# A change to a kernel

A Trainium2 kernel in raw Bass. Each change is traced through the code before it is run; then its result is given, and at the end why.

## The inputs

From the reference program:

~~~python
D_MODEL = 1024
BATCH = 1
SEQ = 512
DEPTH = 1
N_MIXERS = 4
N_HEADS_PER_MIXER = 4
N_HEADS_TOTAL = N_MIXERS * N_HEADS_PER_MIXER
HEAD_DIM = D_MODEL // N_HEADS_TOTAL
GROUP_W = N_HEADS_PER_MIXER * HEAD_DIM
MIX_WIDTH = N_MIXERS * GROUP_W
PROJ_W = 12 * GROUP_W + N_HEADS_PER_MIXER
DIL_PATTERNS = ((128, 1), (512, 4), (2048, 16))
DIFF_DIM = HEAD_DIM // 2
MOBA_BLOCK = 256
MOBA_TOPK = 3
Q_BLOCK = 128
N_BUCKETS = 32
MAX_DISTANCE = 2048
N_BIAS_HEADS = 3 * N_HEADS_PER_MIXER
N_GROUPS = 4
EXPERTS_PER_GROUP = 8
N_EXPERTS = N_GROUPS * EXPERTS_PER_GROUP
TOP_K_INNER = 2
D_EXPERT = D_MODEL // 4
RMS_EPS = 1e-6
NEG_INF = -1e30
kernel_name = "hybrid_dilated_diff_moba_fox_hmoe"
_drawn_inputs = setup_inputs
def setup_inputs(seed: int = 0) -> dict:
    key = jax.random.key(seed)
    ks = jax.random.split(key, 21)
    f32 = jnp.float32
    def nrm(k, shape, scale):
        return jax.random.normal(k, shape, f32) * scale
    return {
        "x": nrm(ks[0], (BATCH, SEQ, D_MODEL), 1.0),
        "rel_bias": nrm(ks[1], (N_BUCKETS, N_BIAS_HEADS), 0.5),
        "ln1": 1.0 + nrm(ks[2], (DEPTH, D_MODEL), 0.02),
        "w_in": nrm(ks[3], (DEPTH, D_MODEL, PROJ_W), D_MODEL ** -0.5),
        "w_out": nrm(ks[4], (DEPTH, MIX_WIDTH, D_MODEL), MIX_WIDTH ** -0.5),
        "lam_q1": nrm(ks[5], (DEPTH, DIFF_DIM), 0.1),
        "lam_k1": nrm(ks[6], (DEPTH, DIFF_DIM), 0.1),
        "lam_q2": nrm(ks[7], (DEPTH, DIFF_DIM), 0.1),
        "lam_k2": nrm(ks[8], (DEPTH, DIFF_DIM), 0.1),
        "subln_g": 1.0 + nrm(ks[9], (DEPTH, HEAD_DIM), 0.02),
        "b_forget": 2.0 + nrm(ks[10], (DEPTH, N_HEADS_PER_MIXER), 0.1),
        "ln2": 1.0 + nrm(ks[11], (DEPTH, D_MODEL), 0.02),
        "w_group": nrm(ks[12], (DEPTH, D_MODEL, N_GROUPS), D_MODEL ** -0.5),
        "b_group": nrm(ks[13], (DEPTH, N_GROUPS), 0.01),
        "w_expert": nrm(ks[14], (DEPTH, D_MODEL, N_EXPERTS), D_MODEL ** -0.5),
        "b_expert": nrm(ks[15], (DEPTH, N_GROUPS, EXPERTS_PER_GROUP), 0.01),
        "w_gate": nrm(ks[16], (DEPTH, N_EXPERTS, D_MODEL, D_EXPERT), D_MODEL ** -0.5),
        "w_up": nrm(ks[17], (DEPTH, N_EXPERTS, D_MODEL, D_EXPERT), D_MODEL ** -0.5),
        "w_down": nrm(ks[18], (DEPTH, N_EXPERTS, D_EXPERT, D_MODEL), D_EXPERT ** -0.5),
        "ln_f": 1.0 + nrm(ks[19], (D_MODEL,), 0.02),
    }
def setup_inputs(seed=0):
    import zlib
    import numpy as np
    out = dict(_drawn_inputs(seed))
    spreads = {}
    factors = {'lam_q2': 4.813,
     'lam_k2': 5.969,
     'subln_g': 3.496,
     'b_forget': 25.424,
     'b_group': 27.539,
     'b_expert': 7.411,
     'ln_f': 8.024,
     'ln2': 2.823}
    for name, (base, spread) in spreads.items():
        noise = np.random.default_rng([zlib.crc32(name.encode()), seed]).standard_normal(out[name].shape)
        drawn = base * np.exp(spread * noise) if base else spread * noise
        out[name] = __import__('jax').numpy.asarray(drawn.astype(out[name].dtype))
    for name, factor in factors.items():
        out[name] = (out[name] * factor).astype(out[name].dtype)
    return out
~~~

## The kernel

This version passes the check below. Parts that the changes do not touch are left out, as marked.

~~~python
import math
from contextlib import ExitStack
import concourse.bass as bass
from concourse import mybir
ALU = mybir.AluOpType
ACT = mybir.ActivationFunctionType
AX = mybir.AxisListType
F32 = mybir.dt.float32
BF16 = mybir.dt.bfloat16
U32 = mybir.dt.uint32
I32 = mybir.dt.int32
P = 128
S = 512
D = 1024
NT = S // P
KC = D // P
HD = 64
H = 4
GW = H * HD
A, B, C, F = range(4)
# ... lines 21 to 23 left out
EPS = 1e-6
LAMBDA_INIT = 0.8 - 0.6 * math.exp(-0.3 * 0)
NG, EPG = 4, 8
# ... lines 27 to 32 stand in the diff
NSLOT = 12
def plan_front():
    def project(m, groups):
        return [("proj", m, g, s) for g in groups for s in range(KC)]
# ... lines 37 to 44 left out
    for n in range(n_units + 8):
        m, at = divmod(n, per_mixer)
# ... lines 47 to 57 left out
        if 0 <= i < NT:
            half = lambda z: [("out", i, z, s) for s in range(KC)]
# ... lines 60 to 88 left out
    last = NT - 1
# ... lines 90 to 92 left out
def uses(plan, kinds):
    at, first = 0, {}
# ... lines 95 to 101 left out
def hybrid_layer(nc, x, rel_bias, ln1, w_in, w_out, lam_q1, lam_k1, lam_q2, lam_k2, subln_g, b_forget,
# ... lines 103 to 109 left out
    t_of, parts = {}, []
# ... lines 111 to 114 left out
    with ExitStack() as ctx:
        def sb(name, shape, dt=F32):
            return ctx.enter_context(nc.sbuf_tensor(name, shape, dt))
        def sem(name):
            return ctx.enter_context(nc.semaphore(name))
        bank = {b: ctx.enter_context(nc.psum_tensor(f"bank_{b}", [P, 512], F32))
                for b in ("P0", "P1", "S0", "S1", "T0", "T1", "O0", "O1")}
        pbank = [bank["P0"], bank["P1"]]
        sbank = [bank["S0"], bank["S1"]]
# ... lines 124 to 126 left out
        ring_flat = sb("ring", [P, NSLOT * SLOT + zcols])
        ring = ring_flat[:, 0:NSLOT * SLOT].rearrange("p (a b) -> p a b", a=NSLOT)
        fv = ring_flat[:, (NSLOT - 1) * SLOT:].rearrange("p (c n) -> p c n", c=KC)
        hT = sb("hT", [P, KC, S])
# ... lines 131 to 134 left out
        sc = sb("sc", [P, 4, S])
        pt = sb("pt", [P, 2, S])
        hrow = sb("hrow", [P, 2, D])
        junk = sb("junk", [P, D], BF16)
        sqh = sb("sqh", [P, GW])
        lnb = sb("lnb", [P, D])
        ident = sb("ident", [P, P])
        upto = sb("upto", [P, S])
        before = sb("before", [P, P])
# ... lines 144 to 150 stand in the diff
        subg = sb("subg", [P, HD])
        bf = sb("bf", [P, H])
        wr = sb("wr", [P, KC, NG + E])
        rb = sb("rb", [P, NG + E])
# ... lines 155 to 164 left out
        zt = sb("zt", [P, 4, NT * H])
        logit = sb("logit", [P, NT, NG + E])
        pick = sb("pick", [P, 4, E])
        picks = sb("picks", [P, NT, 4])
        oh = sb("oh", [P, NT, 2, E])
# ... lines 170 to 185 stand in the diff
        onehot_rows = sc[0:BUCKETS + 2, 0:2, :].rearrange("p a b -> p (a b)")[:, 0:SPAN]
        table_rows = sc[0:12, 2:4, :].rearrange("p a b -> p (a b)")[:, 0:SPAN]
        oT = vv[:, 0, :, :].rearrange("p i n -> p (i n)").rearrange("p (c t) -> p c t", c=KC)
        xres = qk[:, 0, :, :].rearrange("p (a b) s -> p a (b s)", a=2)
        spread = gb[:, 0, 0:2, :].rearrange("p a b -> p (a b)").bitcast(BF16)
        wout = ring[:, 0:4, :].rearrange("p a b -> p (a b)").rearrange("p (c n) -> p c n", c=KC)
        xg = qk[:, 1, :, :].rearrange("p (a b) s -> p a (b s)", a=2)
# ... lines 193 to 207 stand in the diff
        s_wout = [sem(f"s_wout{i}") for i in range(4)]
        s_strip = [sem(f"s_strip{m}") for m in range(3)]
        s_xres = [sem(f"s_xres{i}") for i in range(2)]
        s_tabout = sem("s_tabout")
        s_h2out = [sem(f"s_h2out{i}") for i in range(NT)]
        s_const, s_pool = sem("s_const"), sem("s_pool")
        s_lfused, s_zraw = sem("s_lfused"), sem("s_zraw")
        N_SMALL = 10
        s_sq, s_hrow = sem("s_sq"), sem("s_hrow")
        s_pfull, s_pempty = sem("s_pfull"), sem("s_pempty")
        s_tfull, s_tempty = sem("s_tfull"), sem("s_tempty")
        s_score, s_biased, s_exp, s_mix = map(sem, ("s_score", "s_biased", "s_exp", "s_mix"))
        s_pv, s_onorm = sem("s_pv"), sem("s_onorm")
# ... lines 221 to 236 stand in the diff
        s_sum, s_sq3, s_orow, s_out = map(sem, ("s_sum", "s_sq3", "s_orow", "s_out"))
        def landed(eng, item, n=1):
            eng.wait_ge(s_pempty, P_AT[item] + n)
# ... lines 240 to 251 left out
            for dst, src in expert_chunks(e, b)[0:2]:
                eng.dma_start(dst, src).then_inc(s_wgu[b], 16)
        def load_down(eng, e, b):
# ... lines 255 to 261 stand in the diff
            return bass.AP(table_d.tensor, m * H * SPAN, [[1, P], [SPAN, H], [1, S]])
        def falling(v):
            return v[:, :, ::-1]
# ... lines 265 to 268 left out
        def _(sp):
            for i in range(NT):
                sp.dma_start(xo[:, i, :], x[0, i * P:(i + 1) * P, :]).then_inc(s_xin[i], 16)
                if i == 0:
                    sp.dma_start(lnb[:], ln1.to_broadcast([P, D])).then_inc(s_ln1b, 16)
# ... lines 274 to 281 left out
            sp.wait_ge(s_hrow, NT)
            sp.dma_start(lnb[:], ln2.to_broadcast([P, D])).then_inc(s_ln2b, 16)
            for j in range(4):
# ... lines 285 to 290 stand in the diff
                sp.wait_ge(s_pfull, P_AT[("proj", m, g)] + 1)
                load_gate_up(sp, z, z + 2)
                load_down(sp, z, z + 2)
            sp.wait_ge(s_score, t_of[(16 * F - 1, 0)] + 1)
# ... lines 295 to 306 left out
                sp.dma_start(h2_d[i * P:(i + 1) * P, :], hrow[:, i % 2, :]).then_inc(s_h2out[i], 16)
            sp.wait_ge(s_pfull, P_AT[("slot", NT - 1)] + 1)
            sp.dma_start(lnfb, ln_f.rearrange("(a n) -> a n", a=1).to_broadcast([P, D])).then_inc(s_lnfb, 16)
# ... lines 310 to 329 stand in the diff
            sp.wait_ge(s_out, 16 * NT)
        @block.gpsimd
        def _(pool):
# ... lines 333 to 336 left out
                made += 1
            pool.iota(iota_e[:], [[1, E]], base=0, channel_multiplier=0,
# ... lines 339 to 347 stand in the diff
                    (upto, ALU.is_ge, 0.0, 0, 1, -1), (before, ALU.is_gt, 0.0, 0, 1, -1),
                    (future, ALU.is_ge, NEG, P - 1, -1, -1)):
                pool.affine_select(out=tile[:], in_=tile[:], compare_op=op, fill=fill, base=base,
                                   pattern=[[step, tile.shape[1]]], channel_multiplier=cm).then_inc(s_const, 1)
            roots = [0]
            def inverse_root(dst, src, scale):
# ... lines 354 to 356 left out
                pool.tensor_scalar(tmp, src, scale, EPS, ALU.mult, ALU.add).then_inc(s_root, 1)
                pool.wait_ge(s_root, roots[0])
                return pool.tensor_tensor(dst, tmp, power[:, 0:n], ALU.pow)
            for item in plan:
                kind = item[0]
                if kind == "ln1":
# ... lines 363 to 368 stand in the diff
                    inverse_root(rs[:, 1, i:i + 1], ms[:, 1, i:i + 1], 1.0).then_inc(s_rs2, 1)
# ... lines 370 to 406 stand in the diff
        @block.scalar
        def _(act):
# ... lines 409 to 414 left out
            for item in plan:
                kind = item[0]
                if kind == "hT" and item[1] == NT - 1:
                    for z, v in enumerate((lam_q1, lam_k1, lam_q2, lam_k2)):
                        act.dma_start(lamv[:, z, :], v.to_broadcast([P, HD // 2])).then_inc(s_small, 16)
                    act.dma_start(subg[:], subln_g.to_broadcast([P, HD])).then_inc(s_small, 16)
                    act.dma_start(bf[:], b_forget.to_broadcast([P, H])).then_inc(s_small, 16)
# ... lines 422 to 460 left out
                elif kind == "z":
                    act.wait_ge(s_zin, 1)
                    act.activation(zt[:, 1, :], zt[:, 0, :], ACT.Abs).then_inc(s_zabs, 1)
                    act.wait_ge(s_zabs, 1)
                    act.activation(zt[:, 2, :], zt[:, 1, :], ACT.Exp, scale=-1.0).then_inc(s_zexp, 1)
                    act.wait_ge(s_zexp, 1)
                    act.activation(zt[:, 3, :], zt[:, 2, :], ACT.Ln, bias=1.0).then_inc(s_zln, 1)
                elif kind == "oT":
                    i = item[1]
                    for z in range(2):
                        k = T_AT[item] + z
                        if i and not z:
                            act.wait_ge(s_pfull, P_AT[("out", i - 1, 1)] + 1)
# ... lines 474 to 479 stand in the diff
                    act.activation(junk[:], xo[:, i, :], ACT.Square, scale=1.0 / 32,
                                   accum_out=ms[:, 1, i:i + 1]).then_inc(s_sq2, 1)
                elif kind == "weights":
                    i = item[1]
                    act.wait_ge(s_pick, i + 1)
                    act.activation(gexp[:, i, :], logit[:, i, 0:NG], ACT.Exp, bias=picks[:, i, 3:4],
# ... lines 486 to 511 stand in the diff
                for j in range(2):
                    pair_steps(it, j, False, False)
            for j in range(2):
                pair_steps(E // 4 - 1, j, False, True)
            act.wait_ge(s_crowd, 1)
            with act.register("act_crowd") as r:
                act.reg_load(r, crowd[0:1, 0:1])
                with act.If(act.snap(r) > CAP):
                    with act.Fori(0, E, 1) as e:
                        for a in range(FT):
                            act.wait_ge(s_dgu, FT * e + (a + 1))
                            act.activation(dense_act[:, a, :], pbank[0][:], ACT.Silu).then_inc(s_dsilu, 1)
# ... lines 524 to 530 left out
        def _(pe):
            def open_p(k):
                if k >= 2:
                    pe.wait_ge(s_pempty, k - 1)
# ... lines 535 to 539 left out
            def turn8(item, src):
                for z in range(2):
                    k = T_AT[item] + z
                    t = open_t(k)
                    for c in range(4):
                        last = pe.transpose(t[:, c * P:(c + 1) * P], src[:, (4 * z + c) * P:(4 * z + c + 1) * P], ident[:])
                    last.then_inc(s_tfull, 1)
            for item in plan:
                kind = item[0]
                if kind == "table":
                    pe.wait_ge(s_const, 8)
                    pe.wait_ge(s_tabin, 48)
                    k = P_AT[item]
                    for z, (a, b) in enumerate(((0, 512), (512, SPAN))):
                        pe.matmul(open_p(k + z)[0:12, 0:b - a], relb[:], onehot_rows[:, a:b],
                                  start=True, stop=True).then_inc(s_pfull, 1)
                elif kind == "hT":
# ... lines 557 to 559 left out
                elif kind == "proj":
# ... lines 561 to 569 left out
                    if g < 4:
                        last = pe.matmul(o[:], w[:, step, (g % 2) * P:(g % 2 + 1) * P], hT[:, step, :],
                                         start=(step == 0), stop=(step == KC - 1))
                    elif m == F:
                        last = pe.matmul(o[:, 0:GW + H], hT[:, step, (g - 4) * P:(g - 3) * P], fv[:, step, :],
                                         start=(step == 0), stop=(step == KC - 1))
                    else:
                        i, c0 = divmod(2 * step, KC)
                        t0 = (2 * (g - 4) + i) * P
                        for c in (c0, c0 + 1):
                            last = pe.matmul(o[:, i * GW:(i + 1) * GW], hT[:, c, t0:t0 + P], w[:, c, :],
# ... lines 581 to 583 left out
                elif kind == "cb":
                    h = item[1]
                    o = open_p(P_AT[item])
                    for i in range(NT):
                        pe.wait_ge(s_lf, NT * h + i + 1)
                        last = pe.matmul(o[:, i * P:S], lfb_view(i), upto[:, 0:S - i * P],
# ... lines 590 to 593 left out
                elif kind == "score":
# ... lines 595 to 600 left out
                    for s in range(2 if m == B else 1):
# ... lines 602 to 605 left out
                        r0 = (h % 2) * HD + s * kd
                        q = qk[r0:r0 + kd, m % 2, h // 2, i * P:(i + 1) * P]
                        k = qk[r0:r0 + kd, m % 2, 2 + h // 2, 0:nk]
                        last = pe.matmul(sbank[t % 2][:, 0:nk], q, k, start=True, stop=(m != F))
                        if m == F:
                            last = pe.matmul(sbank[t % 2][:, i * P:nk], ident[:], future[:], start=False, stop=True)
                        last.then_inc(s_score, 1)
                elif kind == "turn":
# ... lines 614 to 622 left out
                    for b in range(i + 1):
                        last = pe.transpose(o[:, b * P:(b + 1) * P], sc[:, t % 4, b * P:(b + 1) * P], ident[:])
                    last.then_inc(s_tfull, 1)
                elif kind == "pv":
# ... lines 627 to 634 left out
                    for b in range(i + 1):
                        last = pe.matmul(o[:, h * HD:(h + 1) * HD], pt[:, n % 2, b * P:(b + 1) * P],
# ... lines 637 to 642 left out
                elif kind == "out":
# ... lines 644 to 651 left out
                    last = pe.matmul(o[:], oT[:, c, :], wout[:, c, z * 512:(z + 1) * 512],
# ... lines 653 to 659 left out
                elif kind == "route":
# ... lines 661 to 663 left out
                    for c in range(KC):
                        last = pe.matmul(o[:, 0:NG + E], hT[:, c, i * P:(i + 1) * P], wr[:, c, :],
                                         start=(c == 0), stop=(c == KC - 1))
                    last.then_inc(s_pfull, 1)
                elif kind in ("rank", "count"):
                    i = item[1] if kind == "rank" else NT
                    o = open_p(P_AT[item])
                    pe.wait_ge(s_pick, min(i, NT - 1) + 1)
                    for z in range(min(i, NT - 1) + 1):
                        own = kind == "rank" and z == i
                        last = pe.matmul(o[:, 0:E], before[:] if own else upto[:, P:2 * P], mem[:, z, :],
                                         start=(z == 0), stop=(z == min(i, NT - 1)))
                    last.then_inc(s_pfull, 1)
                elif kind == "slot":
                    i = item[1]
# ... lines 679 to 685 stand in the diff
                for z in range(2):
                    if not first:
                        pe.wait_ge(s_mx, 2 * q + (z - 1))
                    for c in range(4):
                        last = pe.transpose(tbank[z][:, c * P:(c + 1) * P],
                                            xg[:, j, (4 * z + c) * P:(4 * z + c + 1) * P], ident[:])
# ... lines 692 to 729 stand in the diff
            turn_rows(0, 0, True)
            for j in range(2):
                pair_steps(0, j, True, False)
            with pe.Fori(1, E // 4 - 1, 1) as it:
# ... lines 734 to 737 left out
            pe.wait_ge(s_crowd, 1)
            with pe.register("pe_crowd") as r:
                pe.reg_load(r, crowd[0:1, 0:1])
                with pe.If(pe.snap(r) > CAP):
                    pe.wait_ge(s_yd, PAIRS)
                    pe.wait_ge(s_ya, PAIRS)
                    with pe.Fori(0, E, 1) as e:
                        pe.wait_ge(s_dw, 48 * e + 48)
                        pe.wait_ge(s_dcur, e + 1)
# ... lines 747 to 755 stand in the diff
                        for i in range(NT):
                            for half in range(2):
                                n = 2 * i + half
                                if n >= 2:
                                    pe.wait_ge(s_dacc, 2 * NT * e + (n - 1))
                                for a in range(FT):
                                    last = pe.matmul(obank[half][:], dense_hid[:, a, i * P:(i + 1) * P],
                                                     down(0)[:, a, half * 512:(half + 1) * 512],
                                                     start=(a == 0), stop=(a == FT - 1))
                                last.then_inc(s_dy, 1)
        @block.vector
        def _(dve):
            steps = [0]
            def link(ins):
                steps[0] += 1
                ins.then_inc(s_dve, 1)
                dve.wait_ge(s_dve, steps[0])
            def permuted(row):
                return row.rearrange("p (c j) -> p j c", c=KC)
            def normalise(dst, src, r):
                return dve.scalar_tensor_tensor(out=permuted(dst), in0=src.rearrange("p (j c) -> p j c", c=KC),
                                                scalar=r, in1=lnb[:].rearrange("p (j c) -> p j c", c=KC),
                                                op0=ALU.mult, op1=ALU.mult)
            def take(k):
                dve.wait_ge(s_pfull, k + 1)
                return pbank[k % 2]
# ... lines 782 to 788 stand in the diff
            def combine_weights(i):
                w = lambda c: tw[:, i, c:c + 1]
                dve.wait_ge(s_gexp, 2 * i + 2)
                link(dve.reciprocal(w(0), gsc[:, i, 0:1]))
                link(dve.tensor_scalar(w(1), gsc[:, i, 1:2], 1.0, None, ALU.add))
                link(dve.reciprocal(w(2), w(1)))
                link(dve.tensor_tensor(w(3), w(0), w(2), ALU.mult))
                link(dve.tensor_tensor(w(4), w(3), gsc[:, i, 1:2], ALU.mult))
# ... lines 797 to 816 stand in the diff
                    for z, (a, b) in enumerate(((0, 512), (512, SPAN))):
                        o = take(P_AT[item] + z)
                        dve.tensor_copy(table_rows[:, a:b], o[0:12, 0:b - a]).then_inc(s_pempty, 1)
                elif kind == "ln1":
# ... lines 821 to 823 left out
                    if i >= 2:
                        dve.wait_ge(s_tfull, T_AT[("hT", i - 2)] + 2)
# ... lines 826 to 941 left out
                elif kind == "route":
                    i = item[1]
                    o = take(P_AT[item])
                    dve.tensor_tensor(logit[:, i, :], o[:, 0:NG + E], rb[:], ALU.add).then_inc(s_pempty, 1)
                    landed(dve, item)
                elif kind == "pick":
# ... lines 948 to 953 left out
                    link(dve.tensor_tensor(pick[:, 0, :].rearrange("p (g e) -> p g e", g=NG),
                                           e.rearrange("p (g e) -> p g e", g=NG),
                                           pick[:, 3, 0:NG].unsqueeze(2).to_broadcast([P, NG, EPG]), ALU.add))
                    first_max(pick[:, 0, :], E, v1, oh[:, i, 0, :], i)
                    link(dve.scalar_tensor_tensor(out=pick[:, 0, :], in0=oh[:, i, 0, :], scalar=2 * NEG,
# ... lines 959 to 964 stand in the diff
                    dve.tensor_copy(rank[:, i, :], o[:, 0:E]).then_inc(s_pempty, 1)
                    dve.wait_ge(s_pempty, P_AT[item] + 1)
                    link(dve.scalar_tensor_tensor(out=rankm[:], in0=rank[:, i, :], scalar=1.0, in1=mem[:, i, :],
                                                  op0=ALU.add, op1=ALU.mult))
                    if i:
                        dve.wait_ge(s_pfull, P_AT[("slot", i - 1)] + 1)
                    dve.tensor_tensor(spread.rearrange("p (e s) -> p e s", e=E),
                                      rankm[:].unsqueeze(2).to_broadcast([P, E, CAP]),
                                      iota_s[:].unsqueeze(1).to_broadcast([P, E, CAP]), ALU.is_equal).then_inc(s_spread, 1)
# ... lines 974 to 989 stand in the diff
                    landed(dve, item)
                    dve.tensor_copy(crowd[:], busiest[:]).then_inc(s_crowd, 1)
                elif kind == "weights" and item[1] < NT - 1:
# ... lines 993 to 1006 stand in the diff
                if not first:
                    dve.wait_ge(s_yst[j], 16 * it)
                dve.tensor_copy(yrow[:, j, 0:512], (pbank, obank)[j][0][:]).then_inc(s_yd, 1)
# ... lines 1010 to 1015 left out
            dve.wait_ge(s_crowd, 1)
            with dve.register("dve_crowd") as r:
                dve.reg_load(r, crowd[0:1, 0:1])
                with dve.If(dve.snap(r) > CAP):
                    with dve.Fori(0, E, 1) as e:
                        dve.tensor_copy(lcur[:], late[:, :, bass.ds(e, 1)].rearrange("p i e -> p (i e)")).then_inc(s_dcur, 1)
# ... lines 1022 to 1079 left out
~~~

## The check

Each version is built for the chip and then run in the instruction-level simulator with its race detector on. The run must end, and the outputs must be finite and agree with the reference within bounds. A version can fail by a data race, a semaphore race, a deadlock, NaN or inf, wrong values, a read of memory that it has not written, or a refusal by the build. The simulator fills memory that was never written with NaN and refuses most reads of bytes that still belong to an earlier tile.

## Change 1, to the kernel above

~~~diff
--- before.py
+++ after.py
@@ -27,6 +27,8 @@
 E = NG * EPG
 FE = D // 4
 FT = FE // P
+PLACE = 1000.0
+EMPTY = 4096.0
 CAP = 64
 PAIRS = E // 2
 SLOT = KC * GW
@@ -144,7 +146,7 @@
         future = sb("future", [P, P])
         iota_e = sb("iota_e", [P, E])
         iota_s = sb("iota_s", [P, CAP])
-        token = sb("token", [P, 2], BF16)
+        token = sb("token", [P, NT, 3], BF16)
         relb = sb("relb", [BUCKETS + 2, 12])
         lamv = sb("lamv", [P, 4, HD // 2])
         lams = sb("lams", [P, 8])
@@ -170,16 +172,14 @@
         mem = sb("mem", [P, NT, E])
         rank = sb("rank", [P, NT, E])
         rankm = sb("rankm", [P, E])
-        slotf = sb("slotf", [P, NT, 2 * PAIRS])
-        slott = sb("slott", [P, PAIRS])
+        slotf = sb("slotf", [P, NT, 3 * PAIRS])
+        slotn = sb("slotn", [P, 3, PAIRS])
         idx = sb("idx", [P, PAIRS], U32)
+        dest = sb("dest", [P, PAIRS], U32)
         gexp = sb("gexp", [P, NT, NG])
         gsc = sb("gsc", [P, NT, 4])
         tw = sb("tw", [P, NT, 12])
         comb = sb("comb", [P, NT, 2])
-        posf = sb("posf", [P, NT, 2])
-        pos = sb("pos", [P, NT * 2], U32)
-        late = sb("late", [P, NT, E])
         lcur = sb("lcur", [P, NT])
         busiest = sb("busiest", [P, 1])
         crowd = sb("crowd", [P, 1], I32)
@@ -193,15 +193,17 @@
         xgT = gb[:, 1, :, :].rearrange("p a b -> p (a b)").rearrange("p (c s) -> p c s", c=2 * KC)
         lnfb = gb[:, 0, 2:4, :].rearrange("p a b -> p (a b)")
         yrow = hrow
-        gate_act = sc[:, 0:2, 0:FT * CAP]
-        hid = sc[:, 2:4, 0:FT * CAP]
+        gate_act, hid, hidT = (sc[:, z, :].rearrange("p (j f) -> p j f", j=2) for z in range(3))
+        zeros = junk[:].bitcast(F32)
+        slott = zt[:].rearrange("p a b -> p (a b)")[:, 0:3 * PAIRS].rearrange("p (q z) -> p q z", z=3)
+        late = lamv
         ybuf = ring[:, 0:4, :].rearrange("p a b -> p (a b)").rearrange("p (i k n) -> p i k n", i=NT, k=2)
         orow = ring[:, 4:6, :].rearrange("p a b -> p (a b)").rearrange("p (i n) -> p i n", i=NT)
         dense_act = qk[:, 0, 0:2, :]
         dense_hid = qk[:, 0, 2:4, :]
         table_d = nc.dram_tensor("table_scratch", (12, SPAN), F32, kind="Internal").ap()
         h2_d = nc.dram_tensor("h2_scratch", (S, D), F32, kind="Internal").ap()
-        y_d = nc.dram_tensor("y_scratch", (E * CAP, D), F32, kind="Internal").ap()
+        y_d = nc.dram_tensor("y_scratch", (2 * S, D), F32, kind="Internal").ap()
         s_xin = [sem(f"s_xin{i}") for i in range(NT)]
         s_tabin, s_ln1b, s_small, s_ln2b, s_lnfb = map(sem, ("s_tabin", "s_ln1b", "s_small", "s_ln2b", "s_lnfb"))
         s_win = [sem(f"s_win{i}") for i in range(12)]
@@ -221,16 +223,17 @@
         s_lam, s_lamexp = sem("s_lam"), sem("s_lamexp")
         s_zin, s_zabs, s_zexp, s_zln, s_lf = map(sem, ("s_zin", "s_zabs", "s_zexp", "s_zln", "s_lf"))
         s_x2, s_sq2, s_h2 = map(sem, ("s_x2", "s_sq2", "s_h2"))
-        s_pick, s_gexp, s_spread, s_idx, s_pos, s_crowd = map(
-            sem, ("s_pick", "s_gexp", "s_spread", "s_idx", "s_pos", "s_crowd"))
+        s_pick, s_gexp, s_spread, s_idx, s_dest, s_crowd = map(
+            sem, ("s_pick", "s_gexp", "s_spread", "s_idx", "s_dest", "s_crowd"))
+        s_zeros, s_yzero, s_xzero = map(sem, ("s_zeros", "s_yzero", "s_xzero"))
         s_dve = sem("s_dve")
         s_rs1, s_rs2, s_rs3, s_osq, s_ors, s_root = map(sem, ("s_rs1", "s_rs2", "s_rs3", "s_osq", "s_ors", "s_root"))
         s_wgu = [sem(f"s_wgu{b}") for b in range(4)]
         s_wdn = [sem(f"s_wdn{b}") for b in range(4)]
         s_xg = [sem(f"s_xg{b}") for b in range(2)]
         s_yst = [sem(f"s_yst{b}") for b in range(2)]
-        s_mt, s_mx, s_gu, s_silu, s_hid, s_down, s_yd, s_ya = map(
-            sem, ("s_mt", "s_mx", "s_gu", "s_silu", "s_hid", "s_down", "s_yd", "s_ya"))
+        s_mt, s_mx, s_gu, s_silu, s_hid, s_turned, s_hidT, s_down, s_yd, s_ya = map(
+            sem, ("s_mt", "s_mx", "s_gu", "s_silu", "s_hid", "s_turned", "s_hidT", "s_down", "s_yd", "s_ya"))
         s_dw, s_dgu, s_dsilu, s_dhid, s_dy, s_dacc, s_dcur = map(
             sem, ("s_dw", "s_dgu", "s_dsilu", "s_dhid", "s_dy", "s_dacc", "s_dcur"))
         s_yg = [sem(f"s_yg{i}") for i in range(NT)]
@@ -255,7 +258,7 @@
             dst, src = expert_chunks(e, b)[2]
             eng.dma_start(dst, src).then_inc(s_wdn[b], 16)
         def gate_up(b):
-            return [ring[:, 3 * b + z, :].rearrange("p (c f) -> p c f", c=KC) for z in range(2)]
+            return ring[:, 3 * b:3 * b + 2, :].rearrange("p u (c f) -> p c u f", c=KC)
         def down(b):
             return ring[:, 3 * b + 2, :].rearrange("p (a n) -> p a n", a=FT)
         def strip(m):
@@ -285,6 +288,9 @@
                 sp.wait_ge(s_pfull, P_AT[("proj", j // 3, 2 * (j % 3) + 1)] + 1)
                 sp.dma_start(ring[:, j, :].rearrange("p (c n) -> p c n", c=2),
                              wout_d[:, 2 * j:2 * j + 2, :]).then_inc(s_wout[j], 16)
+            sp.wait_ge(s_zeros, 1)
+            sp.dma_start(y_d.rearrange("(p a) (h n) -> p (a h) n", p=P, h=2),
+                         zeros.unsqueeze(1).to_broadcast([P, 2 * 2 * S // P, D // 2])).then_inc(s_yzero, 16)
             sp.wait_ge(s_biased, t_of[(16 * B - 1, 0)] + 1)
             sp.dma_start(gb[:, 0], strip(C)).then_inc(s_strip[C], 16)
             for z, (m, g) in enumerate(((C, 5), (F, 7))):
@@ -310,20 +316,27 @@
             with sp.Fori(1, E // 4, 1) as it:
                 for pair in range(2):
                     for j in (2 * pair, 2 * pair + 1):
-                        sp.wait_ge(s_gu, 4 * it + (j - 3))
+                        sp.wait_ge(s_gu, 2 * it + (pair - 1))
                         load_gate_up(sp, 4 * it + j, (j + 2) % 4)
                     for j in (2 * pair, 2 * pair + 1):
-                        sp.wait_ge(s_down, 4 * it + (j - 3))
+                        sp.wait_ge(s_down, 2 * it + (pair - 1))
                         load_down(sp, 4 * it + j, (j + 2) % 4)
             sp.wait_ge(s_crowd, 1)
+            sp.wait_ge(s_down, PAIRS)
             with sp.register("sp_crowd") as r:
                 sp.reg_load(r, crowd[0:1, 0:1])
                 with sp.If(sp.snap(r) > CAP):
-                    sp.wait_ge(s_down, E)
                     with sp.Fori(0, E, 1) as e:
                         sp.wait_ge(s_dcur, e + 1)
                         for dst, src in expert_chunks(e, 0):
                             sp.dma_start(dst, src).then_inc(s_dw, 16)
+                    sp.wait_ge(s_dacc, 2 * NT * E)
+            for j in range(2):
+                sp.wait_ge(s_yst[j], 16 * (PAIRS // 2))
+            for i in range(NT):
+                for k in range(2):
+                    r0 = k * S + i * P
+                    sp.dma_start(ybuf[:, i, k], y_d[r0:r0 + P, :]).then_inc(s_yg[i], 16)
             for i in range(NT):
                 sp.wait_ge(s_orow, i + 1)
                 sp.dma_start(out[0, i * P:(i + 1) * P, :], orow[:, i, :]).then_inc(s_out, 16)
@@ -339,9 +352,9 @@
                       allow_small_or_imprecise_dtypes=True).then_inc(s_const, 1)
             pool.iota(iota_s[:], [[1, CAP]], base=1, channel_multiplier=0,
                       allow_small_or_imprecise_dtypes=True).then_inc(s_const, 1)
-            pool.iota(token[:, 0:1], [[0, 1]], base=0, channel_multiplier=1,
+            pool.iota(token[:, :, 0], [[0, NT]], base=0, channel_multiplier=1,
                       allow_small_or_imprecise_dtypes=True).then_inc(s_const, 1)
-            pool.memset(token[:, 1:2], 1.0).then_inc(s_const, 1)
+            pool.memset(token[:, :, 1], 1.0).then_inc(s_const, 1)
             pool.wait_ge(s_pool, made)
             for tile, op, fill, base, step, cm in (
                     (ident, ALU.not_equal, 1.0, 0, -1, 1),
@@ -363,6 +376,8 @@
                     i = item[1]
                     pool.wait_ge(s_sq, i + 1)
                     inverse_root(rs[:, 0, i:i + 1], ms[:, 0, i:i + 1], 1.0).then_inc(s_rs1, 1)
+                    if i == NT - 1:
+                        pool.memset(zeros, 0.0).then_inc(s_zeros, 1)
                 elif kind == "ln2":
                     i = item[1]
                     pool.wait_ge(s_sq2, i + 1)
@@ -370,37 +385,29 @@
                 elif kind == "onorm" and item[1] // 4 == B:
                     pool.wait_ge(s_osq, item[1] - 4 * B + 1)
                     inverse_root(onrm[:, 1, :], onrm[:, 0, :], 1.0 / HD).then_inc(s_ors, 1)
+            pool.wait_ge(s_score, len(parts))
+            pool.memset(xg, 0.0).then_inc(s_xzero, 1)
             def gather(pair):
                 pool.indirect_dma_start(out=xg[:, pair % 2], out_offset=None, in_=h2_d[:, :],
-                                        in_offset=bass.IndirectOffsetOnAxis(ap=idx[:, pair:pair + 1], axis=0)
-                                        ).then_inc(s_xg[pair % 2], 16)
+                                        in_offset=bass.IndirectOffsetOnAxis(ap=idx[:, pair:pair + 1], axis=0),
+                                        bounds_check=S - 1, oob_is_err=False).then_inc(s_xg[pair % 2], 16)
+            pool.wait_ge(s_xzero, 1)
             pool.wait_ge(s_idx, 1)
             for i in range(NT):
                 pool.wait_ge(s_h2out[i], 16)
             gather(0)
             gather(1)
+            pool.wait_ge(s_dest, 1)
+            pool.wait_ge(s_yzero, 16)
             for pair in range(PAIRS):
                 if pair + 2 < PAIRS:
                     pool.wait_ge(s_mt, 2 * pair + 2)
                     gather(pair + 2)
                 pool.wait_ge(s_yd, pair + 1)
                 pool.wait_ge(s_ya, pair + 1)
-                pool.dma_start(y_d[pair * P:(pair + 1) * P, :], yrow[:, pair % 2, :]).then_inc(s_yst[pair % 2], 16)
-            for j in range(2):
-                pool.wait_ge(s_yst[j], 16 * (PAIRS // 2))
-            pool.wait_ge(s_pos, 1)
-            pool.wait_ge(s_crowd, 1)
-            pool.wait_ge(s_down, E)
-            with pool.register("pool_crowd") as r:
-                pool.reg_load(r, crowd[0:1, 0:1])
-                with pool.If(pool.snap(r) > CAP):
-                    pool.wait_ge(s_dacc, 2 * NT * E)
-            for i in range(NT):
-                for k in range(2):
-                    n = 2 * i + k
-                    pool.indirect_dma_start(out=ybuf[:, i, k], out_offset=None, in_=y_d[:, :],
-                                            in_offset=bass.IndirectOffsetOnAxis(ap=pos[:, n:n + 1], axis=0)
-                                            ).then_inc(s_yg[i], 16)
+                pool.indirect_dma_start(out=y_d[:, :], in_=yrow[:, pair % 2, :], in_offset=None,
+                                        out_offset=bass.IndirectOffsetOnAxis(ap=dest[:, pair:pair + 1], axis=0),
+                                        bounds_check=2 * S - 1, oob_is_err=False).then_inc(s_yst[pair % 2], 16)
             for i in range(NT):
                 pool.wait_ge(s_sq3, i + 1)
                 inverse_root(rs[:, 2, i:i + 1], ms[:, 2, i:i + 1], 1.0).then_inc(s_rs3, 1)
@@ -474,6 +481,8 @@
                         copy_out(k, falling(oT[:, 4 * z:4 * z + 4, :]), tbank[k % 2][:].rearrange("p (c t) -> p c t", c=4))
                 elif kind == "ln2":
                     i = item[1]
+                    if i == 0:
+                        act.wait_ge(s_yzero, 16)
                     landed(act, ("out", i, 1))
                     if i:
                         act.wait_ge(s_sq2, i)
@@ -486,26 +495,22 @@
                                    accum_out=gsc[:, i, 0:1]).then_inc(s_gexp, 1)
                     act.activation(gsc[:, i, 1:2], picks[:, i, 1:2], ACT.Exp, scale=-1.0,
                                    bias=picks[:, i, 2:3]).then_inc(s_gexp, 1)
-            def rows_to_chunks(q, first, j):
+            def rows_to_chunks(q, j):
                 for z in range(2):
                     act.wait_ge(s_mt, 2 * q + (z + 1))
                     act.activation(xgT[:, 8 * j + 4 * z:8 * j + 4 * z + 4, :],
                                    tbank[z][:].rearrange("p (c t) -> p c t", c=4), ACT.Copy).then_inc(s_mx, 1)
             def pair_steps(it, j, first, last):
                 q = 2 * it + j
-                for z in range(2):
-                    e = 4 * it + (2 * j + z)
-                    act.wait_ge(s_gu, e + 1)
-                    act.activation(gate_act[:, z, :], sbank[z][:, 0:FT * CAP], ACT.Silu).then_inc(s_silu, 1)
+                act.wait_ge(s_gu, q + 1)
+                act.activation(gate_act[:, j, :], sbank[j][:, 0:FE], ACT.Silu).then_inc(s_silu, 1)
                 if not (last and j == 1):
-                    if not (first and j == 0):
-                        act.wait_ge(s_gu, 2 * q)
-                    rows_to_chunks(q + 1, first, (j + 1) % 2)
-                act.wait_ge(s_down, 2 * q + 2)
+                    rows_to_chunks(q + 1, (j + 1) % 2)
+                act.wait_ge(s_down, q + 1)
                 if not first:
                     act.wait_ge(s_yst[j], 16 * it)
                 act.activation(yrow[:, j, 512:1024], (pbank, obank)[j][1][:], ACT.Copy).then_inc(s_ya, 1)
-            rows_to_chunks(0, True, 0)
+            rows_to_chunks(0, 0)
             for j in range(2):
                 pair_steps(0, j, True, False)
             with act.Fori(1, E // 4 - 1, 1) as it:
@@ -679,7 +684,7 @@
                     o = open_p(P_AT[item])
                     pe.wait_ge(s_spread, i + 1)
                     for q in range(PAIRS):
-                        last = pe.matmul(o[:, 2 * q:2 * q + 2], spread[:, q * P:(q + 1) * P], token[:],
+                        last = pe.matmul(o[:, 3 * q:3 * q + 3], spread[:, q * P:(q + 1) * P], token[:, i, :],
                                          start=True, stop=True)
                     last.then_inc(s_pfull, 1)
             def turn_rows(q, j, first):
@@ -692,38 +697,40 @@
                     last.then_inc(s_mt, 1)
             def pair_steps(it, j, first, last_it):
                 q = 2 * it + j
+                half_of = lambda v, z: v[z * CAP:(z + 1) * CAP, :]
+                buffers = [(2 * j + z + 2) % 4 for z in range(2)]
                 pe.wait_ge(s_mx, 2 * q + 2)
-                for z in range(2):
-                    e = 4 * it + (2 * j + z)
-                    b = (2 * j + z + 2) % 4
+                for b in buffers:
                     pe.wait_ge(s_wgu[b], 32 * it + 32)
-                    if not (first and j == 0):
-                        pe.wait_ge(s_hid, 4 * it + (2 * j + z - 1))
-                    for u, w in enumerate(gate_up(b)):
-                        for a in range(FT):
-                            col = (u * FT + a) * CAP
-                            for c in range(KC):
-                                last = pe.matmul(sbank[z][:, col:col + CAP], w[:, c, a * P:(a + 1) * P],
-                                                 xgT[:, 8 * j + c, z * CAP:(z + 1) * CAP],
-                                                 start=(c == 0), stop=(c == KC - 1))
-                    last.then_inc(s_gu, 1)
+                if not first:
+                    pe.wait_ge(s_hidT, 2 * it + (j - 1))
+                for c in range(KC):
+                    for z, b in enumerate(buffers):
+                        last = pe.matmul(half_of(sbank[j], z), xgT[:, 8 * j + c, z * CAP:(z + 1) * CAP],
+                                         gate_up(b)[:, c, :, :], start=(c == 0), stop=(c == KC - 1))
+                last.then_inc(s_gu, 1)
                 if not (last_it and j == 1):
                     pe.wait_ge(s_xg[(j + 1) % 2], 16 * (it + j) + 16)
                     turn_rows(q + 1, (j + 1) % 2, False)
+                pe.wait_ge(s_hid, q + 1)
+                for a in range(FT):
+                    last = pe.transpose(sbank[j][:, a * P:(a + 1) * P], hid[:, j, a * P:(a + 1) * P], ident[:])
+                last.then_inc(s_turned, 1)
+                pe.wait_ge(s_hidT, q + 1)
+                for b in buffers:
+                    pe.wait_ge(s_wdn[b], 16 * it + 16)
+                if not first:
+                    pe.wait_ge(s_yd, 2 * it + (j - 1))
+                    pe.wait_ge(s_ya, 2 * it + (j - 1))
                 y = (pbank, obank)[j]
-                for z in range(2):
-                    b = (2 * j + z + 2) % 4
-                    pe.wait_ge(s_hid, 4 * it + (2 * j + z + 1))
-                    pe.wait_ge(s_wdn[b], 16 * it + 16)
-                    if not first and z == 0:
-                        pe.wait_ge(s_yd, 2 * it + (j - 1))
-                        pe.wait_ge(s_ya, 2 * it + (j - 1))
-                    for half in range(2):
-                        for a in range(FT):
-                            last = pe.matmul(y[half][z * CAP:(z + 1) * CAP, :], hid[:, z, a * CAP:(a + 1) * CAP],
+                for half in range(2):
+                    for a in range(FT):
+                        for z, b in enumerate(buffers):
+                            slots = slice(a * P + z * CAP, a * P + (z + 1) * CAP)
+                            last = pe.matmul(half_of(y[half], z), hidT[:, j, slots],
                                              down(b)[:, a, half * 512:(half + 1) * 512],
                                              start=(a == 0), stop=(a == FT - 1))
-                    last.then_inc(s_down, 1)
+                last.then_inc(s_down, 1)
             pe.wait_ge(s_tempty, T_N)
             pe.wait_ge(s_pempty, P_N)
             pe.wait_ge(s_xg[0], 16)
@@ -747,9 +754,9 @@
                         for a in range(FT):
                             if a:
                                 pe.wait_ge(s_dhid, FT * e + a)
-                            for u, w in enumerate(gate_up(0)):
+                            for u in range(2):
                                 for c in range(KC):
-                                    last = pe.matmul(pbank[u][:], w[:, c, a * P:(a + 1) * P], hT[:, c, :],
+                                    last = pe.matmul(pbank[u][:], gate_up(0)[:, c, u, a * P:(a + 1) * P], hT[:, c, :],
                                                      start=(c == 0), stop=(c == KC - 1))
                             last.then_inc(s_dgu, 1)
                         pe.wait_ge(s_dhid, FT * e + FT)
@@ -782,7 +789,7 @@
             def first_max(v, n, top, onehot, i):
                 link(dve.tensor_reduce(top, v, AX.X, ALU.max))
                 link(dve.tensor_scalar(pick[:, 1, 0:n], v, top, None, ALU.is_equal))
-                link(dve.scalar_tensor_tensor(out=pick[:, 2, 0:n], in0=pick[:, 1, 0:n], scalar=-1000.0,
+                link(dve.scalar_tensor_tensor(out=pick[:, 2, 0:n], in0=pick[:, 1, 0:n], scalar=-PLACE,
                                               in1=iota_e[:, 0:n], op0=ALU.mult, op1=ALU.add))
                 link(dve.tensor_reduce(picks[:, i, 0:1], pick[:, 2, 0:n], AX.X, ALU.min))
                 link(dve.tensor_scalar(onehot, pick[:, 2, 0:n], picks[:, i, 0:1], None, ALU.is_equal))
@@ -797,20 +804,13 @@
                 for k in range(2):
                     link(dve.tensor_tensor_reduce(pick[:, 1, :], oh[:, i, k, :], rank[:, i, :], 1.0, 0.0,
                                                   ALU.mult, ALU.add, w(5 + k)))
-                    link(dve.tensor_tensor_reduce(pick[:, 2, :], oh[:, i, k, :], iota_e[:], 1.0, 0.0,
-                                                  ALU.mult, ALU.add, w(7 + k)))
                 link(dve.tensor_scalar(tw[:, i, 9:11], tw[:, i, 5:7], float(CAP), None, ALU.is_lt))
                 link(dve.tensor_tensor(comb[:, i, :], tw[:, i, 3:5], tw[:, i, 9:11], ALU.mult))
-                link(dve.tensor_scalar(tw[:, i, 5:7], tw[:, i, 5:7], CAP - 1.0, None, ALU.min))
-                link(dve.scalar_tensor_tensor(out=posf[:, i, :], in0=tw[:, i, 7:9], scalar=float(CAP),
-                                              in1=tw[:, i, 5:7], op0=ALU.mult, op1=ALU.add))
                 link(dve.tensor_scalar(pick[:, 0, :], oh[:, i, 0, :], w(3), None, ALU.mult))
                 link(dve.scalar_tensor_tensor(out=pick[:, 1, :], in0=oh[:, i, 1, :], scalar=w(4),
                                               in1=pick[:, 0, :], op0=ALU.mult, op1=ALU.add))
                 link(dve.scalar_tensor_tensor(out=late[:, i, :], in0=rank[:, i, :], scalar=float(CAP),
                                               in1=pick[:, 1, :], op0=ALU.is_ge, op1=ALU.mult))
-                if i == NT - 1:
-                    dve.tensor_copy(pos[:], posf[:].rearrange("p i k -> p (i k)")).then_inc(s_pos, 1)
             for item in plan:
                 kind = item[0]
                 if kind == "table":
@@ -959,6 +959,7 @@
                                                   in1=pick[:, 0, :], op0=ALU.mult, op1=ALU.add))
                     first_max(pick[:, 0, :], E, v2, oh[:, i, 1, :], i)
                     dve.tensor_tensor(mem[:, i, :], oh[:, i, 0, :], oh[:, i, 1, :], ALU.add).then_inc(s_pick, 1)
+                    link(dve.tensor_scalar(token[:, i, 2:3], picks[:, i, 0:1], PLACE, None, ALU.add))
                 elif kind == "rank":
                     i = item[1]
                     o = take(P_AT[item])
@@ -974,16 +975,25 @@
                 elif kind == "slot":
                     i = item[1]
                     o = take(P_AT[item])
-                    dve.tensor_copy(slotf[:, i, :], o[:, 0:2 * PAIRS]).then_inc(s_pempty, 1)
+                    dve.tensor_copy(slotf[:, i, :], o[:, 0:3 * PAIRS]).then_inc(s_pempty, 1)
                     if i:
                         landed(dve, item)
-                        v = slotf[:, i, :].rearrange("p (q z) -> p q z", z=2)
+                        v = slotf[:, i, :].rearrange("p (q z) -> p q z", z=3)
                         link(dve.scalar_tensor_tensor(out=v[:, :, 0], in0=v[:, :, 1], scalar=float(i * P), in1=v[:, :, 0],
                                                       op0=ALU.mult, op1=ALU.add))
                 elif kind == "slots":
                     dve.wait_ge(s_pempty, P_AT[("slot", NT - 1)] + 1)
-                    link(dve.tensor_reduce(slott[:], slotf[:].rearrange("p i (q z) -> p q z i", z=2)[:, :, 0, :], AX.X, ALU.add))
-                    dve.tensor_copy(idx[:], slott[:]).then_inc(s_idx, 1)
+                    link(dve.tensor_reduce(slott, slotf[:].rearrange("p i (q z) -> p q z i", z=3), AX.X, ALU.add))
+                    row, taken, second = (slott[:, :, z] for z in range(3))
+                    link(dve.scalar_tensor_tensor(out=slotn[:, 0, :], in0=taken, scalar=-EMPTY, in1=row,
+                                                  op0=ALU.mult, op1=ALU.add))
+                    dve.tensor_scalar(idx[:], slotn[:, 0, :], EMPTY, None, ALU.add).then_inc(s_idx, 1)
+                    lower = upto[:, CAP - 1:CAP]
+                    link(dve.scalar_tensor_tensor(out=slotn[:, 1, :], in0=second, scalar=lower, in1=iota_e[:, 1::2],
+                                                  op0=ALU.add, op1=ALU.is_equal))
+                    link(dve.scalar_tensor_tensor(out=slotn[:, 2, :], in0=slotn[:, 1, :], scalar=float(S),
+                                                  in1=slotn[:, 0, :], op0=ALU.mult, op1=ALU.add))
+                    dve.tensor_scalar(dest[:], slotn[:, 2, :], EMPTY, None, ALU.add).then_inc(s_dest, 1)
                 elif kind == "count":
                     o = take(P_AT[item])
                     dve.tensor_reduce(busiest[:], o[:, 0:E], AX.X, ALU.max).then_inc(s_pempty, 1)
@@ -993,14 +1003,11 @@
                     combine_weights(item[1])
             def pair_steps(it, j, first):
                 q = 2 * it + j
-                for z in range(2):
-                    e = 4 * it + (2 * j + z)
-                    dve.wait_ge(s_silu, e + 1)
-                    if not (first and j == 0):
-                        dve.wait_ge(s_down, 4 * it + (2 * j + z - 1))
-                    dve.tensor_tensor(hid[:, z, :], gate_act[:, z, :], sbank[z][:, FT * CAP:2 * FT * CAP],
-                                      ALU.mult).then_inc(s_hid, 1)
-                dve.wait_ge(s_down, 2 * q + 2)
+                dve.wait_ge(s_silu, q + 1)
+                dve.tensor_tensor(hid[:, j, :], gate_act[:, j, :], sbank[j][:, FE:2 * FE], ALU.mult).then_inc(s_hid, 1)
+                dve.wait_ge(s_turned, q + 1)
+                dve.tensor_copy(hidT[:, j, :], sbank[j][:, 0:FE]).then_inc(s_hidT, 1)
+                dve.wait_ge(s_down, q + 1)
                 if first and j == 0:
                     for i in range(NT):
                         dve.wait_ge(s_h2out[i], 16)
~~~

### Trace

1. Inventory, in diff order.
   - Constants `PLACE`, `EMPTY`. `token` becomes `[P, NT, 3]`; `slotf` has 48 columns; `slotn` and `dest` are new; `posf`, `pos`, `late` go.
   - Aliases: `gate_act/hid/hidT` on `sc` rows 0 to 2, `zeros` on `junk`, `slott` on `zt`, `late` on `lamv`. `y_d` has 1024 rows.
   - Semaphores `s_dest`, `s_zeros`, `s_yzero`, `s_xzero`, `s_turned`, `s_hidT`; `gate_up` is one 4-D view.
   - SP: zero-fill of `y_d`, per-pair counts, plain `ybuf` loads.
   - Pool: token iota, two memsets, bounded gathers, a scatter in place of the store and the late gather.
   - ACT: wait on `s_yzero`; one silu per pair.
   - PE: 3-column slot matmuls, slots on output partitions, transposes of `hid`, dense indexing.
   - DVE: token column, idx/dest arithmetic, pair steps.

2. Space: `slotf` +256 B, `slotn` over old `slott` +128, `dest` +64, `token` +20, minus 32+32+512. The net is -108 B per partition.

3. Does the zero fill have the right shape and order? `y_d` splits as a=8, h=2, n=512, so `(a h)`=16, and the source is broadcast to `2*2*S//P`=16. `junk` is 1024 bf16 = 512 fp32. Pool writes `zeros` after `pool.wait_ge(s_sq, i + 1)` with i=3, so all four ln1 squares that use `junk` are complete. SP waits `s_zeros`; ACT waits `s_yzero` 16 before its ln2 square rewrites `junk`; the scatters wait `s_yzero` too. Any use of `junk` in left-out ACT lines between is unseen. SP needs only early events before this DMA, so no cycle forms.

4. Aliases `late`, `slott`. `lamv` is `[P, 4, 32]`, exactly `[P, NT, E]`; its lambda use precedes routing. `zt` holds 64 floats, 48 used; its forget-gate chain feeds `s_lf`, the `cb` matmuls and the F scores, all upstream of `slots`. The DVE readers of the lambda use and of the forget-gate chain are in left-out lines.

5. Do the token columns reach PE in time? Pool fills columns 0 and 1 under `s_const`. DVE writes column 2 with `picks + PLACE`; picks hold index - 1000, so it is the second expert, 0 to 31, exact in bf16. The op is inside `link`, before DVE's later `s_spread` increment, which PE waits for. Output columns 0 to 47 of one bank each get a single `start=True` matmul. The Trainium skill's PSUM page says such a flag clears bits and not data, so the 16 sequential groups survive.

6. Index arithmetic. `tensor_reduce` takes `[P,16,3,4]` to `[P,16,3]`. For a taken slot idx = row - 4096 + 4096 = row; for an empty one it is 4096, above `S - 1`, and is skipped. `upto[:, 63:64]` is 1 for p ≤ 63. Slot q, p below 64 holds expert 2q: `second + 1 == 2q + 1`. Above, `second == 2q + 1`. Both agree with `iota_e[:, 1::2]`. dest = row or row + 512; an empty slot gives 4096 or 4608, above 1023. Row k*S + token matches `r0 = k * S + i * P`. Each read of `slott` or `slotn` follows a linked write.

7. Do skipped rows leave unwritten memory? `xg` is `qk[:, 1]`, zeroed after `pool.wait_ge(s_score, len(parts))`, when the last score matmul has read it, and gathers wait `s_xzero`. In later pairs a skipped row keeps an earlier finite row, whose result the scatter skips. Dropped choices leave zero rows in `y_d`, multiplied by comb = 0.

8. Gate matmuls. Per c, z=0 writes partitions 0-63 and z=1 writes 64-127 of `sbank[j]`, so two groups are open in one bank. Does one's `start` break the other? The skill's PSUM page puts the zero region at bank × written quadrants; quadrants 0-1 and 2-3 are disjoint. Moving `[P, 2, 256]` gives 512 columns, exactly one bank; stationary is `[P, 64]`. The output is written as a 2-D slice against a 3-D moving pattern with equal element count; nothing printed refuses it.

9. Pair handshake. q=0: PE gate, `s_gu`=1; ACT silu, `s_silu`=1; PE turns rows of pair 1; DVE `hid`, `s_hid`=1; PE transposes, `s_turned`=1; DVE copies `hidT`; PE down, `s_down`=1; copies give `s_yd`, `s_ya`=1. q=1 uses the other sbank, `sc` halves and y banks.
   q=2 (it=1, j=0): PE waits `s_hidT` ≥ 1, so every reader of `sbank[0]` is done. The transposes overwrite columns 0 to 255 only after `s_hid` q+1, hence after silu and the product. DVE rewrites `hidT[0]` after having waited `s_down` 2, past PE's read of pair 0. y banks wait `s_yd` and `s_ya` ≥ 1.
   q=15: no turn; final counts are 16. No cycle.

10. Removed ACT wait `s_gu, 2*q`: it guarded `xgT` of the other half. Writing chunks of q+1 needs gate matmuls of q-1; ACT has already waited `s_gu` q+1. It is covered. `s_mx` counts of `turn_rows` are unchanged and fit.

11. Down layout: transposing `hid[:, j, a*P:...]` puts hidden unit a*128+p on partition p, matching the old operand; columns `a*P + z*CAP` select expert z's slots. The z groups again use separate quadrants.

12. SP weight loads: buffer reuse for expert 4it+j needs pair 2it-2+pair, the printed count 2it+pair-1. At it=7, pair=1 that is 14, so pair 13 is finished. Old `s_down` at E is replaced by `PAIRS`=16; other old counts could only sit in left-out lines.

13. Output path. The removed Pool waits, except `s_pos`, which is gone, stand on SP: `s_crowd`, `s_down`, `s_dacc` in the If, then `s_yst[j]` 128 each. `ybuf` overlaps weight buffers 0 and 1, whose last reads are behind `s_down` 16 or `s_dacc`. Each `s_yg[i]` still gets 32.

14. Are scatters ordered? Scatters of pairs q and q+1 may be in flight together, both with `out=y_d[:, :]`. The rows written are unique per token and choice, so actual bytes are disjoint. Same-parity scatters are separated by `s_yst[j]` waits before `yrow` is refilled. A detector that took the whole tensor as the footprint would object, but no printed line shows that.

15. Weighing: no fault was established. The riskiest new access is the indirect scatter into `y_d`, closed by disjoint `dest` values, `pool.wait_ge(s_yzero, 16)` and SP's final `s_yst` waits. The next risk is the 3-D moving operand. The forecast is a pass.

Verdict before the run: it passes the check (chance of passing: 77 in 100).

### Result

The version passed the check.

## Why change 1 passed

A near version failed with a data race:

~~~text
RaceCondition: Serialization hazard (Pool instruction with Q7 core 4 writing SBUF partitions 64-79 then Pool instruction with Q7 core 0 writing SBUF partitions 64-79): the earlier instruction is Pool instruction #14 and engine Pool is only synchronized with Pool instructions through #4 when the current instruction issues; two Q7 cores both reading, or both writing, the same 16 SBUF partitions at the same time can corrupt data and hang the Pool engine (seen on trn2 hardware). Make the Pool engine wait for the earlier instruction's completion before it issues the current one.
Earlier instruction:
[cut]
~~~

From that version to this one:

~~~diff
--- before.py
+++ after.py
@@ -148,5 +148,4 @@
         iota_s = sb("iota_s", [P, CAP])
         token = sb("token", [P, NT, 3], BF16)
-        eslot = sb("eslot", [P, PAIRS])
         relb = sb("relb", [BUCKETS + 2, 12])
         lamv = sb("lamv", [P, 4, HD // 2])
@@ -357,7 +356,4 @@
                       allow_small_or_imprecise_dtypes=True).then_inc(s_const, 1)
             pool.memset(token[:, :, 1], 1.0).then_inc(s_const, 1)
-            for z in range(2):
-                pool.iota(eslot[z * CAP:(z + 1) * CAP, :], [[2, PAIRS]], base=z, channel_multiplier=0,
-                          allow_small_or_imprecise_dtypes=True).then_inc(s_const, 1)
             pool.wait_ge(s_pool, made)
             for tile, op, fill, base, step, cm in (
@@ -557,5 +553,5 @@
                 kind = item[0]
                 if kind == "table":
-                    pe.wait_ge(s_const, 10)
+                    pe.wait_ge(s_const, 8)
                     pe.wait_ge(s_tabin, 48)
                     k = P_AT[item]
@@ -993,5 +989,7 @@
                                                   op0=ALU.mult, op1=ALU.add))
                     dve.tensor_scalar(idx[:], slotn[:, 0, :], EMPTY, None, ALU.add).then_inc(s_idx, 1)
-                    link(dve.tensor_tensor(slotn[:, 1, :], second, eslot[:], ALU.is_equal))
+                    lower = upto[:, CAP - 1:CAP]
+                    link(dve.scalar_tensor_tensor(out=slotn[:, 1, :], in0=second, scalar=lower, in1=iota_e[:, 1::2],
+                                                  op0=ALU.add, op1=ALU.is_equal))
                     link(dve.scalar_tensor_tensor(out=slotn[:, 2, :], in0=slotn[:, 1, :], scalar=float(S),
                                                   in1=slotn[:, 0, :], op0=ALU.mult, op1=ALU.add))
~~~

The easiest place to break was the compare that marks a slot as a token's second choice, because its expected expert number depends on the partition half. The near version built that number on Pool: `pool.iota(eslot[z * CAP:(z + 1) * CAP, :]` for z=0 and z=1. With `CAP = 64`, the z=1 iota starts at partition 64. Q7 cores count from the operand's start partition, so its core 0 writes partitions 64-79. The neighbouring constant writes start at 0 over all 128 partitions, so there core 4 writes 64-79. That is the message's pair; the earlier instruction is likely one such write, possibly the `token` memset, but #14 is not named. No wait separates them: `pool.wait_ge(s_pool, made)` comes after the iotas.

The rule comes from the message: two cores both writing the same 16 partitions need a completion wait between them, even, as here, for different tensors.

The passing version has no `eslot`. It folds the half into `lower = upto[:, CAP - 1:CAP]` and compares on DVE with `iota_e[:, 1::2]`. The printed Pool constant writes all start at partition 0, so each core keeps its 16 partitions. Four iota/memset and four select increments make `pe.wait_ge(s_const, 8)` exact.

The trace in hindsight. The forecast was right. Step 6 decided the value question: it verified `lower`, the comparison on both halves and the out-of-range empties 4096 and 4608. It never asked why the half is derived from `upto`, and no step tested Pool writes for their start partition, so the hazard behind the near version went unexamined. The recounts hold: -108 B, 16 broadcast rows, 48 slot columns, `s_yst` at 128. Steps 3, 4 and 12 leaned on left-out lines for other users of `junk`, the earlier DVE readers of the aliased buffers and the old counts. The pass settles, for the simulator only, step 8's 3-D moving operand and step 14's doubt about scatters flagged over the whole of `y_d`; behaviour on a chip is not run.

To carry over. When a change adds Pool compute instructions, check the start partition of each operand against unawaited Pool neighbours: a start at 64 beside full-width writes puts different Q7 cores on the same 16 partitions, even in different tensors.
